# A change to a kernel

A Trainium2 kernel in raw Bass. Each change is traced through the code before it is run; then its result is given, and at the end why.

## The inputs

From the reference program:

~~~python
D_MODEL = 1024
BATCH = 1
SEQ = 512
DEPTH = 2
PLE_DIM = 256
HEAD_DIM = 64
DA_HEADS = 4
DA_V = 2 * HEAD_DIM
DA_QK = DA_HEADS * 2 * HEAD_DIM
DA_WIDTH = DA_HEADS * DA_V
MLA_HEADS = 8
MLA_NOPE = 64
MLA_ROPE = 32
MLA_V = 64
MLA_Q_RANK = 256
MLA_KV_RANK = 128
MLA_WIDTH = MLA_HEADS * MLA_V
SW_HEADS = 8
SW_KV_HEADS = 2
SW_GROUP = SW_HEADS // SW_KV_HEADS
SW_WINDOW = 128
SW_WIDTH = SW_HEADS * HEAD_DIM
N_BRANCHES = 3
REL_BUCKETS = 32
REL_MAX_DIST = 128
BIAS_HEADS = DA_HEADS + SW_HEADS
Q_BLOCK = 128
ROPE_THETA = 10000.0
EPS = 1e-6
NEG = -1e30
IN_SIZES = (DA_QK, DA_QK, DA_WIDTH, DA_WIDTH,
            MLA_Q_RANK, MLA_KV_RANK, MLA_ROPE, MLA_WIDTH,
            SW_HEADS * HEAD_DIM, SW_KV_HEADS * HEAD_DIM, SW_KV_HEADS * HEAD_DIM, SW_WIDTH,
            N_BRANCHES * D_MODEL)
IN_TOTAL = sum(IN_SIZES)
N_A_LAYERS = DEPTH // 2
N_B_LAYERS = DEPTH - N_A_LAYERS
RMS_EPS = 1e-6
RET_HEADS = D_MODEL // 256
RET_QK_DIM = D_MODEL // RET_HEADS
RET_CHUNK = 128
def setup_inputs(seed=0):
    out = dict(first_inputs(seed))
    for name, value in second_inputs(seed + 1).items():
        if name != "x":
            out[name + "_2"] = value
    return out
def setup_inputs(seed=0):
    import zlib
    import numpy as np
    out = dict(_drawn_inputs(seed))
    spreads = {}
    factors = {'mla_q_norm': 3.226,
     'sw_sinks': 3.552,
     'ret_gn_gain_2': 4.827,
     'kv_norm_2': 5.278,
     'norm_mix_post_2': 4.051,
     'norm_ffn_pre_2': 3.164,
     'norm_ffn_post_2': 4.727,
     'ffn_conv_b_2': 4.657}
    for name, (base, spread) in spreads.items():
        noise = np.random.default_rng([zlib.crc32(name.encode()), seed]).standard_normal(out[name].shape)
        drawn = base * np.exp(spread * noise) if base else spread * noise
        out[name] = __import__('jax').numpy.asarray(drawn.astype(out[name].dtype))
    for name, factor in factors.items():
        out[name] = (out[name] * factor).astype(out[name].dtype)
    return out
~~~

## The kernel

This version passes the check below. Parts that the changes do not touch are left out, as marked.

~~~python
import math
from contextlib import ExitStack, contextmanager
import numpy as np
import concourse.bass as bass
from concourse import mybir
F32 = mybir.dt.float32
F32R = mybir.dt.float32r
I32 = mybir.dt.int32
ALU = mybir.AluOpType
ACT = mybir.ActivationFunctionType
P = 128
SEQ = 512
QT = SEQ // P
D = 1024
KT = D // P
# ... lines 16 to 31 left out
S0, TURN, OUTB = 4, 6, 7
# ... lines 33 to 79 left out
class Tally:
# ... lines 81 to 85 left out
    def up(self, name, n=1):
        self.k[name] = self.k.get(name, 0) + n
    def add(self, name, n):
        self.up(name, n)
        return n
    def one(self, name):
        return self.add(name, 1)
    def at(self, name, plus=0):
        value = self.base.get(name, 0) + self.k.get(name, 0) + plus
        assert not isinstance(value, int) or value > 0, (name, value)
        return value
# ... lines 97 to 103 left out
        before, c0 = dict(self.k), self.c
# ... lines 105 to 169 left out
def two_stacks_kernel(nc, d, out):
    scratch = nc.dram_tensor("bias_vectors", (2, BHEADS, RV), F32, kind="Internal").ap()
    copies = nc.dram_tensor("bias_copies", (BHEADS, P, RV), F32, kind="Internal").ap()
    with ExitStack() as ctx:
        sems = {n: ctx.enter_context(nc.semaphore(n)) for n in SEMAPHORES}
# ... lines 175 to 178 left out
        HH = sb("h_hi", [P, KT, SEQ], F32R)
        HL = sb("h_lo", [P, KT, SEQ], F32R)
# ... lines 181 to 187 left out
        RSTD = sb("rstd", [P, SEQ])
        RSTD2 = sb("rstd2", [P, SEQ])
        VAR = sb("var", [P, SEQ])
        TA = sb("ta", [P, SEQ])
        TB = sb("tb", [P, SEQ])
        TC = sb("tc", [P, SEQ])
# ... lines 194 to 197 left out
        def at(name, shape, offset, dt=F32):
            size = int(np.prod(shape[1:])) * 4
            assert offset + size <= arena_bytes, (name, offset + size, arena_bytes)
            return nc.alloc_sbuf_tensor_at(name, shape, dt, offset=base + offset)
# ... lines 202 to 212 left out
        QNH = at("qn_hi", [P, 2, SEQ], o, F32R)
        QNL = at("qn_lo", [P, 2, SEQ], o + 2 * T1, F32R)
        KNH = at("kvn_hi", [P, 1, SEQ], o + 4 * T1, F32R)
        KNL = at("kvn_lo", [P, 1, SEQ], o + 5 * T1, F32R)
        KR = at("k_rope", [P, SEQ], o + 6 * T1)
        CK = at("c_k", [P, SEQ], o + 7 * T1)
        CV = at("c_v", [P, QT, P], o + 8 * T1)
        LQ = at("lat_q", [P, 3, SEQ], o + 9 * T1)
# ... lines 221 to 227 left out
        SS = [at(f"probs{n}", [P, SEQ], o + (13 + n) * T1) for n in range(4)]
# ... lines 229 to 279 left out
        def gain(name, k=0):
            c = GAINS[name] + k
            return G[:, c:c + 1]
        banks = [ctx.enter_context(nc.psum_tensor(f"bank{b}", [P, SEQ], F32)) for b in range(8)]
        block = ctx.enter_context(nc.Block())
        @block.sync
        def _(sp):
            t = Tally(sp)
            for dst, src in ((X[:], d["x_t"]), (G[:], d["gains"]), (COLS[:], d["columns"]), (ID[:], d["ident"]),
# ... lines 289 to 293 left out
                sp.dma_start(dst, src).then_inc(sems["loaded"], t.add("loaded", 16))
            def load(w, width, i):
# ... lines 296 to 299 left out
                sp.dma_start(RAW[slot][:, 0:width * P], src).then_inc(sems[f"raw{slot}"], t.add(f"raw{slot}", 16))
# ... lines 301 to 311 left out
            sp.dma_start(out, X[:]).then_inc(sems["stored"], t.add("stored", 16))
            sp.wait_ge(sems["stored"], t.at("stored"))
        @block.gpsimd
        def _(pool):
# ... lines 316 to 320 left out
            def fetch(dst, src):
                pool.dma_start(dst, src).then_inc(sems["stage_loads"], t.add("stage_loads", 16))
            t.up("scratch", 32)
            pool.wait_ge(sems["scratch"], t.at("scratch"))
            for h in range(BHEADS):
                pool.dma_start(copies[h], scratch[0 if h < 4 else 1, h:h + 1, :].to_broadcast([P, RV])).then_inc(sems["spread"], t.add("spread", 16))
# ... lines 327 to 329 left out
            for h in range(4):
                pool.dma_start(BDA[:, h, :], window(h, P - 1, SEQ)).then_inc(sems["biased"], t.add("biased", 16))
            for h in range(8):
                pool.dma_start(BSW[:, h % 4, h // 4 * 2 * P:(h // 4 + 1) * 2 * P],
                        window(4 + h, SEQ // 2 + P - 1, 2 * P)).then_inc(sems["biased"], t.add("biased", 16))
# ... lines 335 to 389 left out
        MLA_TILES = ((1, 0, 1, 2), (2, 0, 2, 3), (2, 1, 2, 3), (3, 0, 2, 4), (3, 1, 2, 4), (0, 0, 2, 4), (0, 1, 2, 4),
                     (1, 0, 1, 4))
        @block.tensor
        def _(pe):
            t = Tally(pe)
            class Programs:
# ... lines 396 to 402 left out
                def setup(self):
# ... lines 404 to 407 left out
                    t.up("operand")
                    pe.wait_ge(sems["operand"], t.at("operand"))
# ... lines 410 to 414 left out
                    t.up("operand", 2)
                def products(self, bank, tile, width, hi, lo, k, start, stop):
                    slot = t.c % RING
                    w = slice(tile * P, (tile + 1) * P)
                    pe.matmul(banks[bank][:], WH[slot][:, w], hi[:, k, :], start=start, stop=False)
                    pe.matmul(banks[bank][:], WH[slot][:, w], lo[:, k, :], start=False, stop=False)
                    return pe.matmul(banks[bank][:], WL[slot][:, w], hi[:, k, :], start=False, stop=stop)
# ... lines 422 to 425 left out
                    ins.then_inc(sems["chunk_done"], t.one("chunk_done"))
# ... lines 427 to 429 left out
                    pe.wait_ge(sems["evicted"], t.at("evicted", LBANKS - of))
                def whole(self, bank, hi=HH, lo=HL, of=LBANKS, fresh=False):
                    self.bank_free(of)
                    self.begin()
                    for k in range(KT):
                        if fresh:
                            pe.wait_ge(sems["operand"], t.at("operand", k + 1 - KT))
                        ins = self.products(bank, k, 8, hi, lo, k, k == 0, k == KT - 1)
                    self.finish(ins)
                def some(self, bank, k, of):
# ... lines 440 to 442 left out
                    ins = self.products(bank, k, 8, HH, HL, k, k == 0, k == KT - 1)
                    if k == KT - 1:
                        self.finish(ins)
                def sums(self, bank, n, src, name="squared"):
                    for k in range(n):
                        t.up(name)
                        pe.wait_ge(sems[name], t.at(name))
                        ins = pe.matmul(banks[bank][:], ONES[:], src(k), start=(k == 0), stop=(k == n - 1))
                    ins.then_inc(sems["summed"], t.one("summed"))
                def prenorm(self, sq):
                    self.sums(OUTB, KT, lambda k: sq[:, k, :])
                def postnorm(self, m):
                    pe.matmul(banks[OUTB][:], ONES[:], TC[:], start=True, stop=True).then_inc(sems["summed"], t.one("summed"))
                def turn_v(self, src, bank=TURN):
                    for b in range(QT):
                        ins = pe.transpose(banks[bank][:, b * P:(b + 1) * P], src[:, b * P:(b + 1) * P], ID[:])
                    ins.then_inc(sems["v_turned"], t.one("v_turned"))
                def latents(self, l):
                    t.up("operand", KT)
                    for j in range(7):
# ... lines 463 to 474 stand in the diff
                        r = slice(64 * m, 64 * m + 64)
                        keys = CK if kind == "sw" else AK
                        t.up("scored")
                        pe.wait_ge(sems["scored"], t.at("scored"))
                        q = slice(i * P, (i + 1) * P)
                        kk = slice(kb * P, (kb + n) * P)
                        o_ = banks[S0 + m][:, 0:n * P]
                        ins = pe.matmul(o_, AQ[r, q], keys[r, kk], start=True, stop=(kind != "mla"))
                        if kind == "mla":
                            rr = slice(64 * m, 64 * m + ROPE)
                            ins = pe.matmul(o_, AR[rr, q], KR[rr, kk], start=False, stop=True)
                        ins.then_inc(sems["s_ready"], t.one("s_ready"))
                    def t_unit(u, i):
                        _, n = key_blocks(kind, i)
# ... lines 489 to 492 left out
                        for b in range(n):
                            ins = pe.transpose(banks[TURN][:, b * P:(b + 1) * P], SS[u % 4][:, b * P:(b + 1) * P], ID[:])
                        ins.then_inc(sems["turned"], t.one("turned"))
                    def pv_unit(n_unit, i, m, more=False):
# ... lines 497 to 499 left out
                        for b in range(n):
# ... lines 501 to 504 left out
                            ins = pe.matmul(banks[OUTB][r, i * P:(i + 1) * P], v, PT[n_unit % 2][:, b * P:(b + 1) * P],
                                            start=(b == 0), stop=(b == n - 1))
                        ins.then_inc(sems["pv_done"], t.one("pv_done"))
                    def mla_tile(n):
                        bank, k, of_k, of = MLA_TILES[n]
                        hi, lo = (KNH, KNL) if of_k == 1 else (QNH, QNL)
# ... lines 511 to 514 left out
                        ins = self.products(bank, n, 8, hi, lo, k, k == 0, k == of_k - 1)
                        if n == 7:
                            self.finish(ins)
                        elif k == of_k - 1:
                            ins.then_inc(sems["part_done"], t.one("part_done"))
                    def project(first, last):
                        for n in range(first, last):
                            if kind == "sw":
                                self.some(n // 8, n % 8, 2)
                            elif n < 8:
# ... lines 525 to 529 left out
                            pe.wait_ge(sems["evicted"], t.at("evicted", LBANKS))
                        else:
                            pe.wait_ge(sems["evicted"], t.at("evicted", LBANKS - 1))
# ... lines 533 to 536 left out
                            pe.wait_ge(sems["evicted"], t.at("evicted", LBANKS - ahead))
# ... lines 538 to 548 left out
                    def body(it):
                        more = not isinstance(it, int) or it < 3
                        t.up("o_used")
                        if kind == "da":
                            t.up("sum_used")
                            for i in range(QT):
# ... lines 555 to 557 left out
                                elif more:
                                    pe.wait_ge(sems["evicted"], t.at("evicted", LBANKS - 1))
# ... lines 560 to 576 left out
                            pe.wait_ge(sems["evicted"], t.at("evicted", LBANKS))
                            self.sums(3, 1, lambda k: TA[:])
# ... lines 579 to 584 left out
                                    pe.wait_ge(sems["evicted"], t.at("evicted", LBANKS - (kind == "sw")))
# ... lines 586 to 612 left out
                def linear(self, parts, hi, lo, m, g, src=None):
                    if src is not None:
                        t.up("operand", KT)
                    def body(it):
                        for j in range(2):
# ... lines 618 to 621 left out
                            for c in range(parts):
                                self.begin()
                                n = WIDTH[t.c]
                                for k in range(n):
                                    if src is not None and isinstance(it, int) and it + j == 0:
                                        pe.wait_ge(sems["operand"], t.at("operand", k + 1 - KT))
# ... lines 628 to 630 left out
                def ple(self, l):
                    self.postnorm(M1)
                    t.up("operand", 10)
                    def body(it):
                        for j in range(2):
# ... lines 636 to 638 left out
                            for k in range(KT):
                                if first:
                                    pe.wait_ge(sems["operand"], t.at("operand", k + 1 - 10))
                                self.products(2 * j, k, 10, HH, HL, k, k == 0, k == KT - 1)
                            if first:
                                pe.wait_ge(sems["operand"], t.at("operand"))
# ... lines 645 to 658 left out
                def retention(self):
                    t.up("operand", KT)
                    def body(h):
# ... lines 662 to 666 left out
                            pe.wait_ge(sems["evicted"], t.at("evicted", LBANKS - later))
# ... lines 668 to 677 left out
                        for kt in range(QT):
                            if kt >= 2:
                                t.up("operand")
                                pe.wait_ge(sems["operand"], t.at("operand"))
# ... lines 682 to 689 left out
                        pe.wait_ge(sems["operand"], t.at("operand"))
# ... lines 691 to 709 left out
                def dilated(self):
                    def tiles_of(par, x, ks, fresh=0):
                        hi, lo = (H2H, H2L) if x % 3 == 0 else (HH, HL)
# ... lines 713 to 715 left out
                        for k in ks:
                            if fresh:
                                pe.wait_ge(sems["operand"], t.at("operand", k + 1 + fresh))
# ... lines 719 to 721 left out
                    def post(x, begun):
                        if x % 3 < 2:
                            t.up("operand")
                            pe.wait_ge(sems["operand"], t.at("operand"))
# ... lines 726 to 729 left out
                            pe.matmul(banks[DAUX][:], PERM[:], (TA, TB)[x % 3][:], start=True, stop=True).then_inc(sems["swapped"], t.one("swapped"))
                            t.up("rotated")
                        else:
                            pe.wait_ge(sems["evicted"], t.at("evicted", LBANKS - begun))
# ... lines 734 to 754 left out
                    def pv_unit(par, u):
# ... lines 756 to 761 left out
                        for g in range(3):
                            kb, n = key_blocks("sw" if g == 0 else "da", i)
                            for b in range(n):
                                ins = pe.matmul(banks[OUTB][r, i * P:(i + 1) * P], DVT[par][:, g, kb + b, 64 * m:64 * m + 64],
# ... lines 766 to 789 left out
                    t.up("operand", 2 * KT)
# ... lines 791 to 806 left out
        def _(act):
# ... lines 808 to 818 left out
            def std():
                t.up("var_ready")
                act.wait_ge(sems["var_ready"], t.at("var_ready"))
                act.activation(VAR[:], VAR[:], ACT.Sqrt).then_inc(sems["std_ready"], t.one("std_ready"))
            def squares(n, src, dst):
                for k in range(n):
                    act.activation(dst(k), src(k), ACT.Square).then_inc(sems["squared"], t.one("squared"))
            class Programs:
# ... lines 827 to 833 left out
                def setup(self):
                    act.sem_inc(sems["pt_copied"], 1)
                    hi_part()
                    t.up("operand")
                    t.up("var_ready")
                    act.wait_ge(sems["var_ready"], t.at("var_ready"))
                    act.activation(SIN[:], TA[:], ACT.Sin).then_inc(sems["std_ready"], t.one("std_ready"))
                    act.activation(COS[:], TB[:], ACT.Sin).then_inc(sems["std_ready"], t.one("std_ready"))
# ... lines 842 to 844 left out
                    t.up("operand", 2)
                    act.wait_ge(sems["operand"], t.at("operand"))
                    act.dma_start(scratch[0], RVF[:]).then_inc(sems["scratch"], t.add("scratch", 16))
                    act.dma_start(scratch[1], RVW[:]).then_inc(sems["scratch"], t.add("scratch", 16))
                    act.wait_ge(sems["scratch"], t.at("scratch"))
                    t.up("small")
                def prenorm(self, targets, sq, updated=False):
                    for n, (hi, lo, g) in enumerate(targets):
                        for k in range(KT):
                            if updated:
                                t.up("x_ready")
                                act.wait_ge(sems["x_ready"], t.at("x_ready"))
                            act.activation(hi[:, k, :], X[:, k, :], ACT.Copy, scale=gain(g, k)).then_inc(sems["operand_hi"], t.one("operand_hi"))
                        if n == 0:
                            squares(KT, lambda k: X[:, k, :], lambda k: sq[:, k, :])
                def postnorm(self, m):
                    std()
                    if m is not M1 and STAGES[self.stage - 1].startswith("postffn"):
                        t.up("x_ready", KT)
                def v_out(self, dst, bank=TURN):
                    t.up("v_turned")
                    act.wait_ge(sems["v_turned"], t.at("v_turned"))
                    act.copy(dst, banks[bank][:].rearrange("p (b k) -> p b k", b=QT)).then_inc(sems["v_token"], t.one("v_token"))
                def latents(self, l):
# ... lines 869 to 882 stand in the diff
                        t.up("scored")
                        act.wait_ge(sems["scored"], t.at("scored", CREDITS["scored"]))
                        if kind == "sw":
                            act.activation(sm(ES + u), sm(ST + m), ACT.Exp, bias=sm(NM + u)).then_inc(sems["act_step"], t.one("act_step"))
                        act.activation(SS[u % 4][:, 0:n * P], SS[u % 4][:, 0:n * P], ACT.Exp, bias=sm(NM + u), accum_out=sm(DEN + u)).then_inc(sems["exped"], t.one("exped"))
                    def c_unit(n_unit, i):
                        _, n = key_blocks(kind, i)
                        t.up("turned")
                        act.wait_ge(sems["turned"], t.at("turned", CREDITS["turned"]))
                        t.up("pv_done")
                        act.wait_ge(sems["pv_done"], t.at("pv_done"))
                        act.copy(PT[n_unit % 2][:, 0:n * P], banks[TURN][:, 0:n * P]).then_inc(sems["pt_copied"], t.one("pt_copied"))
                    def silu():
                        t.up("z_ready")
                        act.wait_ge(sems["z_ready"], t.at("z_ready"))
                        act.activation(TC[:], (NZ if kind == "mla" else TC)[:], ACT.Silu).then_inc(sems["gate"], t.one("gate"))
# ... lines 899 to 906 left out
                    def body(it):
                        more = not isinstance(it, int) or it < 3
                        t.up("o_used")
                        if kind == "da":
# ... lines 911 to 921 left out
                            act.activation(TA[:], banks[OUTB][:], ACT.Square).then_inc(sems["squared"], t.one("squared"))
                            if more:
                                self.v_out(VT[:], VBANK)
                            std()
# ... lines 926 to 939 left out
                def gates(self, l):
                    def body(it):
                        for j in range(6):
# ... lines 943 to 945 left out
                            T_ = (TA, TB)[j % 2]
                            act.activation(T_[:], T_[:], ACT.Sigmoid).then_inc(sems["gate"], t.one("gate"))
                    t.turns(4, body)
                def linear(self, parts, hi, lo, m, g, src=None):
                    if src is not None:
                        for k in range(KT):
                            act.copy(hi[:, k, :], src[:, k, :]).then_inc(sems["operand_hi"], t.one("operand_hi"))
                    def body(it):
                        for j in range(2):
# ... lines 955 to 958 left out
                            act.activation((TA, TB)[j][:], banks[j][:], ACT.Square).then_inc(sems["m_squared"], t.one("m_squared"))
                    t.turns(4, body)
                def ple(self, l):
# ... lines 962 to 966 left out
                    def body(it):
                        for j in range(2):
                            hi_part()
                            t.up("chunk_done")
                            act.wait_ge(sems["chunk_done"], t.at("chunk_done", CREDITS["chunk_done"]))
                            act.activation((TA, TB)[j][:], banks[2 * j][:], ACT.Sigmoid).then_inc(sems["gate"], t.one("gate"))
                    t.k["chunk_done"] = t.c - 1
                    t.up("operand", 10)
                    t.turns(4, body)
                def ffn_up(self, l):
                    self.postnorm(M2)
                    self.prenorm([(HH, HL, f"ffnpre{l}")], SQ2, True)
                    def body(it):
                        for j in range(2):
                            hi_part()
                            if j == 0:
                                t.once(it, std)
# ... lines 984 to 1009 left out
                            act.activation(RSQ[:, e, :], RY[:, e, :], ACT.Square).then_inc(sems["squared"], t.one("squared"))
# ... lines 1011 to 1066 left out
        def _(dve):
# ... lines 1068 to 1078 left out
            def signal(name):
                dve.sem_inc(sems[name], 1)
                t.up(name)
            def chunk():
                t.up("chunk_done")
                dve.wait_ge(sems["chunk_done"], t.at("chunk_done", CREDITS["chunk_done"]))
            def split(hi, lo, src):
                dve.tensor_copy(hi, src).then_inc(sems["dve_step"], t.one("dve_step"))
                dve.wait_ge(sems["dve_step"], t.at("dve_step"))
                dve.tensor_tensor(lo, src, hi.bitcast(F32), ALU.subtract).then_inc(sems["dve_step"], t.one("dve_step"))
                dve.wait_ge(sems["dve_step"], t.at("dve_step"))
            def rstd(bank, n, dst=RSTD):
                t.up("summed")
                dve.wait_ge(sems["summed"], t.at("summed"))
                dve.tensor_scalar(VAR[:], banks[bank][:], 1.0 / n, EPS, ALU.mult, ALU.add).then_inc(sems["var_ready"], t.one("var_ready"))
                t.up("std_ready")
                dve.wait_ge(sems["std_ready"], t.at("std_ready"))
                dve.reciprocal(dst[:], VAR[:]).then_inc(sems["dve_step"], t.one("dve_step"))
                dve.wait_ge(sems["dve_step"], t.at("dve_step"))
            class Programs:
# ... lines 1099 to 1105 left out
                def setup(self):
                    for n, c in (("lo_done", RING), ("evicted", LBANKS), ("scored", 2), ("o_used", 1), ("sum_used", 1)):
                        dve.sem_inc(sems[n], c)
                    dve.memset(ONES[:], 1.0).then_inc(sems["dve_step"], t.one("dve_step"))
                    dve.wait_ge(sems["dve_step"], t.at("dve_step"))
# ... lines 1111 to 1113 left out
                    dve.memset(TAB[BUCKETS:BUCKETS + 1, :], 1.0).then_inc(sems["operand"], t.one("operand"))
                    dve.wait_ge(sems["operand"], t.at("operand"))
                    dve.tensor_copy(ANG[:], POSI[:]).then_inc(sems["dve_step"], t.one("dve_step"))
                    dve.wait_ge(sems["dve_step"], t.at("dve_step"))
                    dve.tensor_scalar(ANG[:], ANG[:], COLS[:, 0:1], None, ALU.mult).then_inc(sems["dve_step"], t.one("dve_step"))
                    dve.wait_ge(sems["dve_step"], t.at("dve_step"))
                    dve.tensor_scalar(TC[:], ANG[:], 1.0 / (2 * math.pi), None, ALU.mult).then_inc(sems["dve_step"], t.one("dve_step"))
                    dve.wait_ge(sems["dve_step"], t.at("dve_step"))
                    dve.tensor_scalar(TC[:], TC[:], MAGIC, None, ALU.add).then_inc(sems["dve_step"], t.one("dve_step"))
                    dve.wait_ge(sems["dve_step"], t.at("dve_step"))
                    dve.tensor_scalar(TC[:], TC[:], -MAGIC, None, ALU.add).then_inc(sems["dve_step"], t.one("dve_step"))
                    dve.wait_ge(sems["dve_step"], t.at("dve_step"))
                    for part in (TWO_PI_A, TWO_PI_B, TWO_PI_C):
                        dve.scalar_tensor_tensor(ANG[:], TC[:], -part, ANG[:], ALU.mult, ALU.add).then_inc(sems["dve_step"], t.one("dve_step"))
                        dve.wait_ge(sems["dve_step"], t.at("dve_step"))
                    dve.tensor_scalar(TB[:], ANG[:], math.pi / 2, None, ALU.add).then_inc(sems["dve_step"], t.one("dve_step"))
                    dve.wait_ge(sems["dve_step"], t.at("dve_step"))
                    dve.tensor_scalar(TC[:], TB[:], math.pi, -2 * math.pi, ALU.is_gt, ALU.mult).then_inc(sems["dve_step"], t.one("dve_step"))
                    dve.wait_ge(sems["dve_step"], t.at("dve_step"))
                    dve.tensor_tensor(TB[:], TB[:], TC[:], ALU.add).then_inc(sems["dve_step"], t.one("dve_step"))
                    dve.wait_ge(sems["dve_step"], t.at("dve_step"))
                    dve.tensor_scalar(TB[:], TB[:], 3.1415925, -3.1415925, ALU.min, ALU.max).then_inc(sems["dve_step"], t.one("dve_step"))
                    dve.wait_ge(sems["dve_step"], t.at("dve_step"))
                    dve.tensor_scalar(TA[:], ANG[:], 3.1415925, -3.1415925, ALU.min, ALU.max).then_inc(sems["var_ready"], t.one("var_ready"))
                    t.up("std_ready", 2)
                    dve.wait_ge(sems["std_ready"], t.at("std_ready"))
                    dve.tensor_scalar(SIN[:], SIN[:], COLS[:, 1:2], None, ALU.mult).then_inc(sems["dve_step"], t.one("dve_step"))
                    dve.wait_ge(sems["dve_step"], t.at("dve_step"))
                    for l in range(DEPTH):
                        for a in range(2):
                            ins = dve.tensor_tensor_reduce(TC[:, 0:HEAD], LAM[:, l, 2 * a, :], LAM[:, l, 2 * a + 1, :], 1.0, 0.0,
                                                           ALU.mult, ALU.add, sm(MX + 2 * l + a))
# ... lines 1146 to 1148 left out
                                ins.then_inc(sems["dve_step"], t.one("dve_step"))
                                dve.wait_ge(sems["dve_step"], t.at("dve_step"))
                    t.up("std_ready")
                    dve.wait_ge(sems["std_ready"], t.at("std_ready"))
                    for l in range(DEPTH):
                        dve.tensor_tensor(sm(LAMC + l), sm(DEN + 2 * l + 1), sm(DEN + 2 * l), ALU.subtract).then_inc(sems["dve_step"], t.one("dve_step"))
                        dve.wait_ge(sems["dve_step"], t.at("dve_step"))
                        dve.tensor_scalar(sm(LAMC + l), sm(LAMC + l), -LAM_INIT[l], None, ALU.add).then_inc(sems["dve_step"], t.one("dve_step"))
                        dve.wait_ge(sems["dve_step"], t.at("dve_step"))
                        dve.tensor_scalar(sm(SUBG + l), gain(f"subln{l}"), 1.0 - LAM_INIT[l], None, ALU.mult).then_inc(sems["dve_step"], t.one("dve_step"))
                        dve.wait_ge(sems["dve_step"], t.at("dve_step"))
                    t.up("small")
                    dve.wait_ge(sems["small"], t.at("small"))
                    for n, dst in enumerate((RVF, RVW)):
                        dve.tensor_copy(dst[:, 0:RV // 2], banks[2 * n][0:BHEADS, 0:RV // 2]).then_inc(sems["dve_step"], t.one("dve_step"))
                        dve.wait_ge(sems["dve_step"], t.at("dve_step"))
                        dve.tensor_copy(dst[:, RV // 2:RV], banks[2 * n + 1][0:BHEADS, 0:RV // 2]).then_inc(sems["operand"], t.one("operand"))
                        dve.wait_ge(sems["operand"], t.at("operand"))
                def lo_tile(self, k, hi, lo, g=None):
                    t.up("operand_hi")
                    dve.wait_ge(sems["operand_hi"], t.at("operand_hi"))
                    if g is None:
                        ins = dve.tensor_tensor(lo[:, k, :], X[:, k, :], hi[:, k, :].bitcast(F32), ALU.subtract)
                    else:
                        ins = dve.scalar_tensor_tensor(lo[:, k, :], X[:, k, :], gain(g, k), hi[:, k, :].bitcast(F32), ALU.mult, ALU.subtract)
                    ins.then_inc(sems["operand"], t.one("operand"))
                def prenorm(self, targets):
                    for hi, lo, g in targets:
                        for k in range(KT):
                            self.lo_tile(k, hi, lo, g)
                def postnorm(self, m, target=None):
                    rstd(OUTB, D)
                    for k in range(KT + 3):
                        if k < KT:
                            dve.tensor_tensor(m[:, k, :], m[:, k, :], RSTD[:], ALU.mult).then_inc(sems["dve_step"], t.one("dve_step"))
                        if 0 < k <= KT:
                            dve.wait_ge(sems["dve_step"], t.at("dve_step", -1 if k < KT else 0))
                            dve.tensor_tensor(X[:, k - 1, :], X[:, k - 1, :], m[:, k - 1, :], ALU.add).then_inc(sems["x_ready"], t.one("x_ready"))
                        if target is not None and k >= 3:
                            dve.wait_ge(sems["x_ready"], t.at("x_ready", -2 if k < KT + 1 else 0))
# ... lines 1189 to 1194 stand in the diff
                            rstd(OUTB, D)
# ... lines 1196 to 1217 stand in the diff
                        t.up("biased", 16 * BHEADS)
                        dve.wait_ge(sems["biased"], t.at("biased"))
                def attention(self, kind, l):
                    scale = float((HEAD + ROPE) ** -0.5) if kind == "mla" else float(HEAD ** -0.5)
                    branch = ("da", "mla", "sw").index(kind)
                    def u1(u):
                        i, m = UNITS[u]
                        _, n = key_blocks(kind, i)
                        w = n * P
                        t.up("s_ready")
                        dve.wait_ge(sems["s_ready"], t.at("s_ready"))
                        if kind == "da":
                            if m == 0:
                                t.up("turned")
                            dve.wait_ge(sems["turned"], t.at("turned", CREDITS["turned"] - 2))
# ... lines 1233 to 1240 left out
                        dve.tensor_tensor_reduce(SS[u % 4][:, 0:w], banks[S0 + m][:, 0:w], bias, 1.0, LOWEST, ALU.add, ALU.max, sm(MX + u)).then_inc(sems["dve_step"], t.one("dve_step"))
                        dve.wait_ge(sems["dve_step"], t.at("dve_step"))
# ... lines 1243 to 1247 left out
                    def u2(u):
# ... lines 1249 to 1252 left out
                        if kind == "sw":
                            dve.tensor_tensor(sm(DEN + u), sm(DEN + u), sm(ES + u), ALU.add).then_inc(sems["dve_step"], t.one("dve_step"))
                            dve.wait_ge(sems["dve_step"], t.at("dve_step"))
                        dve.reciprocal(sm(RC1 + u), sm(DEN + u)).then_inc(sems["dve_step"], t.one("dve_step"))
                        dve.wait_ge(sems["dve_step"], t.at("dve_step"))
                        S_ = SS[u % 4][:, 0:w]
                        if kind != "da":
                            dve.tensor_scalar(S_, S_, sm(RC1 + u), None, ALU.mult).then_inc(sems["probs"], t.one("probs"))
                        elif m == 1:
                            dve.tensor_scalar(S_, S_, sm(RC1 + u), sm(LAMC + l), ALU.mult, ALU.mult).then_inc(sems["dve_step"], t.one("dve_step"))
                            dve.wait_ge(sems["dve_step"], t.at("dve_step"))
                            F_ = SS[(u - 1) % 4][:, 0:w]
                            dve.scalar_tensor_tensor(F_, F_, sm(RC1 + u - 1), S_, ALU.mult, ALU.add).then_inc(sems["probs"], t.one("probs"))
                    def evict(dst, bank, s=None):
                        if s is None:
                            dve.tensor_tensor(dst, banks[bank][:], RSTD[:], ALU.mult).then_inc(sems["evicted"], t.one("evicted"))
                            dve.wait_ge(sems["evicted"], t.at("evicted", CREDITS["evicted"]))
                        else:
                            dve.scalar_tensor_tensor(dst, banks[bank][:], s, RSTD[:], ALU.mult, ALU.mult).then_inc(sems["evicted"], t.one("evicted"))
                            dve.wait_ge(sems["evicted"], t.at("evicted", CREDITS["evicted"]))
# ... lines 1273 to 1275 left out
                            dve.tensor_scalar(BT[:], src, 1.0, None, ALU.mult).then_inc(sems["dve_step"], t.one("dve_step"))
                    def sinks(it):
                        if kind == "sw":
                            dve.tensor_scalar(sm(ST, 2), SM[:, bass.ds(SINK + 2 * it, 2)], 1.0, None, ALU.mult).then_inc(sems["dve_step"], t.one("dve_step"))
                            dve.tensor_scalar(sm(NST, 2), SM[:, bass.ds(SINK + 2 * it, 2)], -1.0, None, ALU.mult).then_inc(sems["dve_step"], t.one("dve_step"))
# ... lines 1281 to 1283 left out
                    def mla_evict(n):
# ... lines 1285 to 1287 left out
                        elif n == 1:
                            part()
                            dve.tensor_copy(VF[:], banks[1][:]).then_inc(sems["evicted"], t.one("evicted"))
                        elif n == 2:
                            part()
                            dve.tensor_scalar(AQ[:], banks[2][:], scale, None, ALU.mult).then_inc(sems["evicted"], t.one("evicted"))
                        elif n == 3:
                            part()
                            dve.scalar_tensor_tensor(AR[:], banks[3][:], scale, COS[:], ALU.mult, ALU.mult).then_inc(sems["evicted"], t.one("evicted"))
                        elif n == 4:
                            part()
                            dve.scalar_tensor_tensor(TA[:], banks[0][:], scale, SIN[:], ALU.mult, ALU.mult).then_inc(sems["evicted"], t.one("evicted"))
                            dve.wait_ge(sems["evicted"], t.at("evicted", CREDITS["evicted"]))
                            dve.tensor_tensor(AR[:], AR[:], TA[:], ALU.add).then_inc(sems["dve_step"], t.one("dve_step"))
                            dve.wait_ge(sems["dve_step"], t.at("dve_step"))
                        else:
                            chunk()
                            dve.tensor_copy(AK[:], banks[1][:]).then_inc(sems["evicted"], t.one("evicted"))
                    def gate_tile():
                        if kind != "mla":
                            chunk()
                            evict(TC[:], 3 if kind == "da" else 1)
                        signal("z_ready")
# ... lines 1311 to 1319 left out
                    t.up("v_turned", 0 if kind == "sw" else 4)
# ... lines 1321 to 1338 left out
                        dve.wait_ge(sems["evicted"], t.at("evicted", CREDITS["evicted"]))
                    first_units()
                    gate_tile()
                    def body(it):
# ... lines 1343 to 1389 left out
                        dve.tensor_tensor(TB[:], banks[OUTB][:], TC[:], ALU.mult).then_inc(sems["o_used"], t.one("o_used"))
# ... lines 1391 to 1393 left out
                        if kind == "da":
                            rstd(3, P, RSTD2)
                            signal("sum_used")
                            dve.scalar_tensor_tensor(TB[:], TB[:], sm(SUBG + l), RSTD2[:], ALU.mult, ALU.mult).then_inc(sems["dve_step"], t.one("dve_step"))
                            dve.wait_ge(sems["dve_step"], t.at("dve_step"))
# ... lines 1399 to 1401 left out
                def gates(self, l):
                    def body(it):
                        for j in range(6):
# ... lines 1405 to 1410 left out
                            if b == 0:
                                dve.tensor_tensor(TC[:], T_[:], banks[g + 1][:], ALU.mult).then_inc(sems["evicted"], t.one("evicted"))
                                dve.wait_ge(sems["evicted"], t.at("evicted", CREDITS["evicted"]))
                            else:
                                dve.tensor_tensor(T_[:], T_[:], banks[g + 1][:], ALU.mult).then_inc(sems["evicted"], t.one("evicted"))
                                dve.wait_ge(sems["evicted"], t.at("evicted", CREDITS["evicted"]))
                                dve.tensor_tensor(TC[:], TC[:], T_[:], ALU.add).then_inc(sems["dve_step"], t.one("dve_step"))
# ... lines 1418 to 1422 left out
                def linear(self, parts, hi, lo, m, g, src=None):
                    if src is not None:
                        for k in range(KT):
                            t.up("operand_hi")
                            dve.wait_ge(sems["operand_hi"], t.at("operand_hi"))
                            dve.tensor_tensor(lo[:, k, :], src[:, k, :], hi[:, k, :].bitcast(F32), ALU.subtract).then_inc(sems["operand"], t.one("operand"))
                    dve.memset(TC[:], 0.0).then_inc(sems["dve_step"], t.one("dve_step"))
                    dve.wait_ge(sems["dve_step"], t.at("dve_step"))
                    def body(it):
                        for j in range(2):
# ... lines 1433 to 1442 left out
                            dve.tensor_tensor(TC[:], TC[:], (TA, TB)[j][:], ALU.add).then_inc(sems["dve_step"], t.one("dve_step"))
                            dve.wait_ge(sems["dve_step"], t.at("dve_step"))
                    t.turns(4, body)
                def ple(self, l):
# ... lines 1447 to 1449 left out
                    for k in range(2):
                        dve.tensor_copy(PH[:, k, :], PX[:, k, :]).then_inc(sems["dve_step"], t.one("dve_step"))
                        dve.wait_ge(sems["dve_step"], t.at("dve_step"))
                        dve.tensor_tensor(PL[:, k, :], PX[:, k, :], PH[:, k, :].bitcast(F32), ALU.subtract).then_inc(sems["operand"], t.one("operand"))
                        dve.wait_ge(sems["operand"], t.at("operand"))
                    def body(it):
                        for j in range(2):
# ... lines 1457 to 1464 left out
                            dve.tensor_tensor(xn, xn, T_[:], ALU.add).then_inc(sems["dve_step"], t.one("dve_step"))
                            dve.wait_ge(sems["dve_step"], t.at("dve_step"))
                    t.turns(4, body)
                def ffn_up(self, l):
# ... lines 1469 to 1472 left out
                    def body(it):
                        for j in range(2):
# ... lines 1475 to 1483 left out
                            dve.tensor_scalar(CO[j][:], GE[j][:, 0:SEQ], conv(0), conv(3), ALU.mult, ALU.add).then_inc(sems["dve_step"], t.one("dve_step"))
                            dve.wait_ge(sems["dve_step"], t.at("dve_step"))
                            dve.scalar_tensor_tensor(CO[j][:], GE[j][:, 1:SEQ + 1], conv(1), CO[j][:], ALU.mult, ALU.add).then_inc(sems["dve_step"], t.one("dve_step"))
                            dve.wait_ge(sems["dve_step"], t.at("dve_step"))
                            dve.scalar_tensor_tensor(CO[j][:], GE[j][:, 2:SEQ + 2], conv(2), CO[j][:], ALU.mult, ALU.add).then_inc(sems["gate_in"], t.one("gate_in"))
                            lo_part()
                            chunk()
                            dve.tensor_tensor(TA[:], banks[2 * j + 1][:], RSTD[:], ALU.mult).then_inc(sems["evicted"], t.one("evicted"))
# ... lines 1492 to 1494 left out
                            dve.tensor_tensor(TA[:], TA[:], GL[j][:], ALU.mult).then_inc(sems["dve_step"], t.one("dve_step"))
# ... lines 1496 to 1499 left out
                def retention(self):
# ... lines 1501 to 1503 left out
                    def body(h):
                        for dst, b in ((RQ, 0), (RK, 2)):
                            for a in range(2):
# ... lines 1507 to 1510 left out
                                dve.tensor_tensor((TA, TB)[a][:], banks[b + a][:], RSTD[:], ALU.mult).then_inc(sems["evicted"], t.one("evicted"))
                                dve.wait_ge(sems["evicted"], t.at("evicted", CREDITS["evicted"]))
                            dve.tensor_tensor(dst[:, 0, :], TA[:], RC[:], ALU.mult).then_inc(sems["dve_step"], t.one("dve_step"))
                            dve.wait_ge(sems["dve_step"], t.at("dve_step"))
                            dve.tensor_tensor(TC[:], TB[:], RS[:], ALU.mult).then_inc(sems["dve_step"], t.one("dve_step"))
                            dve.wait_ge(sems["dve_step"], t.at("dve_step"))
                            dve.tensor_tensor(dst[:, 0, :], dst[:, 0, :], TC[:], ALU.subtract).then_inc(sems["rotated"], t.one("rotated"))
                            dve.wait_ge(sems["rotated"], t.at("rotated"))
                            dve.tensor_tensor(dst[:, 1, :], TB[:], RC[:], ALU.mult).then_inc(sems["dve_step"], t.one("dve_step"))
                            dve.wait_ge(sems["dve_step"], t.at("dve_step"))
                            dve.tensor_tensor(TC[:], TA[:], RS[:], ALU.mult).then_inc(sems["dve_step"], t.one("dve_step"))
                            dve.wait_ge(sems["dve_step"], t.at("dve_step"))
                            dve.tensor_tensor(dst[:, 1, :], dst[:, 1, :], TC[:], ALU.add).then_inc(sems["rotated"], t.one("rotated"))
                            dve.wait_ge(sems["rotated"], t.at("rotated"))
                        for j in range(4):
# ... lines 1526 to 1528 left out
                            if j:
                                dve.wait_ge(sems["v_turned"], t.at("v_turned", -1))
                            dve.tensor_tensor(RVF2[:], banks[j][:], RSTD[:], ALU.mult).then_inc(sems["evicted"], t.one("evicted"))
                        for kt in range(QT):
# ... lines 1533 to 1536 left out
                            dve.tensor_tensor(RP[:, kt, kt * P:SEQ], banks[S0 + kt % 2][:, 0:n], dec, ALU.mult).then_inc(sems["operand"], t.one("operand"))
# ... lines 1538 to 1546 left out
                        dve.tensor_scalar(VAR[:], banks[S0][:], 1.0 / RET_V, None, ALU.mult).then_inc(sems["dve_step"], t.one("dve_step"))
# ... lines 1548 to 1557 left out
                        for e in range(4):
                            gn = G[:, bass.ds(GAINS["gn"] + 4 * h + e, 1)]
                            dve.scalar_tensor_tensor(TC[:], RY[:, e, :], gn, RSTD2[:], ALU.mult, ALU.mult).then_inc(sems["dve_step"], t.one("dve_step"))
# ... lines 1561 to 1563 left out
                            dve.tensor_tensor(TC[:], TC[:], RP[:, e, :], ALU.mult).then_inc(sems["dve_step"], t.one("dve_step"))
# ... lines 1565 to 1568 left out
                def dilated(self):
# ... lines 1570 to 1572 left out
                    def evict(par, x):
                        chunk()
                        g, bank = x // 3, banks[dil_bank(par, x)]
                        if x % 3 == 0:
                            dve.scalar_tensor_tensor(TA[:], bank[:], float(HEAD ** -0.5), RSTD[:], ALU.mult, ALU.mult).then_inc(sems["evicted"], t.one("evicted"))
                        else:
                            dve.tensor_tensor((TB if x % 3 == 1 else DF)[:], bank[:], RSTD[:], ALU.mult).then_inc(sems["evicted"], t.one("evicted"))
# ... lines 1580 to 1584 left out
                    def rotate(par, x):
# ... lines 1586 to 1588 left out
                        dve.tensor_tensor(TC[:], banks[DAUX][:], DS[:], ALU.mult).then_inc(sems["dve_step"], t.one("dve_step"))
                        dve.wait_ge(sems["dve_step"], t.at("dve_step"))
                        dve.tensor_tensor(dst, dst, TC[:], ALU.add).then_inc(sems["rotated"], t.one("rotated"))
                    def u1(u):
# ... lines 1593 to 1599 left out
                        for g in range(3):
# ... lines 1601 to 1603 left out
                            dve.tensor_tensor_reduce(DP[u % 2][:, at_:at_ + w], banks[DSCORES[g]][:, 0:w],
                                    DM[g][:, full - w:full], 1.0, LOWEST, ALU.add, ALU.max, sm((MX, RC1, ES)[g] + u)).then_inc(sems["dve_step"], t.one("dve_step"))
# ... lines 1606 to 1619 left out
                    def pair(par, more, it):
# ... lines 1621 to 1639 left out
                        dve.tensor_scalar(DO[:, z, :].rearrange("p o n -> p (o n)"), banks[OUTB][:], 1.0, None, ALU.mult).then_inc(sems["o_used"], t.one("o_used"))
# ... lines 1641 to 1759 left out
~~~

## The check

Each version is built for the chip and then run in the instruction-level simulator with its race detector on. The run must end, and the outputs must be finite and agree with the reference within bounds. A version can fail by a data race, a semaphore race, a deadlock, NaN or inf, wrong values, a read of memory that it has not written, or a refusal by the build. The simulator fills memory that was never written with NaN and refuses most reads of bytes that still belong to an earlier tile.

## Change 1, to the kernel above

~~~diff
--- before.py
+++ after.py
@@ -463,12 +463,13 @@
                         self.whole(j % LBANKS, fresh=(j == 0))
                         if j == 0:
                             self.prenorm(SQ1)
+                        elif j == 4:
+                            self.sums(OUTB, 2, lambda k: SS[k][:])
+                            self.sums(S0, 1, lambda k: SS[2][:])
                     pe.wait_ge(sems["evicted"], t.at("evicted", LBANKS))
                     self.turn_v(VF)
                     t.up("v_token")
                     t.up("operand")
-                    self.sums(OUTB, 2, lambda k: SS[k][:])
-                    self.sums(S0, 1, lambda k: SS[2][:])
                 def attention(self, kind, l):
                     def s_unit(i, m):
                         kb, n = key_blocks(kind, i)
@@ -869,14 +870,13 @@
                     self.prenorm([(HH, HL, f"pre{l}")], SQ1)
                     for j in range(7):
                         hi_part()
-                        if j == 0:
+                        if j == 2:
+                            t.up("operand", KT + 1)
+                            act.wait_ge(sems["operand"], t.at("operand"))
+                            squares(3, lambda k: LQ[:, k, :], lambda k: SS[k][:])
+                        elif j in (0, 4, 5):
                             std()
                     self.v_out(CV[:])
-                    t.up("operand")
-                    act.wait_ge(sems["operand"], t.at("operand"))
-                    squares(3, lambda k: LQ[:, k, :], lambda k: SS[k][:])
-                    std()
-                    std()
                 def attention(self, kind, l):
                     def e_unit(u, m):
                         _, n = key_blocks(kind, UNITS[u][0])
@@ -1189,6 +1189,12 @@
                             self.lo_tile(k - 3, *target)
                 def latents(self, l):
                     self.prenorm([(HH, HL, f"pre{l}")])
+                    def latent(bank, n, k, name, hi, lo):
+                        rstd(bank, n * P, RSTD2)
+                        for a in range(n):
+                            dve.scalar_tensor_tensor(TC[:], LQ[:, k + a, :], gain(name, a), RSTD2[:], ALU.mult, ALU.mult).then_inc(sems["dve_step"], t.one("dve_step"))
+                            dve.wait_ge(sems["dve_step"], t.at("dve_step"))
+                            split(hi[:, a, :], lo[:, a, :], TC[:])
                     for j, dst in enumerate((LQ[:, 0, :], LQ[:, 1, :], LQ[:, 2, :], TA[:], TB[:], CK[:], VF[:])):
                         lo_part()
                         if j == 0:
@@ -1196,22 +1202,19 @@
                         chunk()
                         dve.tensor_tensor(dst, banks[j % LBANKS][:], RSTD[:], ALU.mult).then_inc(sems["evicted"], t.one("evicted"))
                         dve.wait_ge(sems["evicted"], t.at("evicted", CREDITS["evicted"]))
+                        if j == 2:
+                            signal("operand")
+                        elif j == 4:
+                            latent(OUTB, 2, 0, f"mlaq{l}", QNH, QNL)
+                        elif j == 5:
+                            latent(S0, 1, 2, f"mlakv{l}", KNH, KNL)
+                    t.up("v_turned")
                     dve.tensor_tensor(TA[:], TA[:], COS[:], ALU.mult).then_inc(sems["dve_step"], t.one("dve_step"))
                     dve.wait_ge(sems["dve_step"], t.at("dve_step"))
                     dve.tensor_tensor(TB[:], TB[:], SIN[:], ALU.mult).then_inc(sems["dve_step"], t.one("dve_step"))
                     dve.wait_ge(sems["dve_step"], t.at("dve_step"))
-                    dve.tensor_tensor(KR[:], TA[:], TB[:], ALU.add).then_inc(sems["operand"], t.one("operand"))
-                    dve.wait_ge(sems["operand"], t.at("operand"))
-                    t.up("v_turned")
-                    rstd(OUTB, 2 * P, RSTD2)
-                    for k in range(2):
-                        dve.scalar_tensor_tensor(TA[:], LQ[:, k, :], gain(f"mlaq{l}", k), RSTD2[:], ALU.mult, ALU.mult).then_inc(sems["dve_step"], t.one("dve_step"))
-                        dve.wait_ge(sems["dve_step"], t.at("dve_step"))
-                        split(QNH[:, k, :], QNL[:, k, :], TA[:])
-                    rstd(S0, P, RSTD2)
-                    dve.scalar_tensor_tensor(TA[:], LQ[:, 2, :], gain(f"mlakv{l}"), RSTD2[:], ALU.mult, ALU.mult).then_inc(sems["dve_step"], t.one("dve_step"))
+                    dve.tensor_tensor(KR[:], TA[:], TB[:], ALU.add).then_inc(sems["dve_step"], t.one("dve_step"))
                     dve.wait_ge(sems["dve_step"], t.at("dve_step"))
-                    split(KNH[:, 0, :], KNL[:, 0, :], TA[:])
                     t.up("stage_loads", 128)
                     dve.wait_ge(sems["stage_loads"], t.at("stage_loads"))
                     if l == 0:
~~~

### Trace

1. The diff, hunk by hunk.
 - PE `latents`: the sums into OUTB (bank 7, from SS[0], SS[1]) and S0 (bank 4, from SS[2]) move from after `turn_v` to after the chunk j=4. Semaphores `squared`, `summed`.
 - ACT `latents`: the `operand` wait and the three squares LQ to SS move to j=2. The count becomes `KT + 1` instead of 1. The two later `std()` calls move to j=4 and j=5, ahead of `v_out`.
 - DVE: a helper `latent` is added, using TC, RSTD2, LQ, QNH/QNL, KNH/KNL.
 - DVE loop: `signal("operand")` at j=2, `latent(OUTB, ...)` at j=4, `latent(S0, ...)` at j=5.
 - DVE tail: the KR add now increments `dve_step`, not `operand`, and the old latent block is gone.

2. Does the number of `operand` increments per call change? Before, DVE gave KT=8 from `lo_tile` and 1 from the KR add, 9 in all. Now it gives 8 from `lo_tile` and 1 from `signal`, also 9. PE counts `t.up("operand", KT)` and a final `t.up("operand")`, also 9. Its printed waits in `whole` are only for j=0, with values base+1 to base+8, and DVE makes those increments in program order. The PE count stands.

3. Does the signal at j=2 prove that LQ is written? Evictions 0, 1 and 2 write LQ[:,0], LQ[:,1] and LQ[:,2]. Each is followed by `dve.wait_ge(sems["evicted"], t.at("evicted", CREDITS["evicted"]))`. The `sem_inc` therefore runs after completed writes, and does not depend on dispatch order. The PSUM page of the Trainium skill warns that a sequencer increment by itself does not wait for earlier engine work; the wait in front of it supplies that here.

4. Is ACT's wait value exact? Setup counts 1+2=3 on ACT, and the printed DVE setup increments `operand` once for TAB and twice for RVF/RVW, also 3. In layer 0 ACT then waits for 3+9=12, which only the signal completes.
 The old ACT code counted 1 where 9 were made. That was harmless, because `v_out` first waited on `v_turned`, which follows PE's wait for all evictions. That cover is now gone, so the wait has to be exact in layer 1 too.

5. Which other stages raise `operand` between the two `latents` calls? `ple` counts 10 on ACT, matching 8 `lo_tile` increments and 2 for PL.
 `linear` with `src` would add 8 uncounted. But ACT's `linear` begins `act.copy(hi[:, k, :], src[:, k, :])` with no wait, while ACT `gates` ends with a sigmoid that precedes DVE's use of it. A `src` made by `gates` would have no wait of its own inside ACT's `linear`, so the linear that follows `gates` is likely not a `src` user.
 `ffn_up` adds 8 through `lo_tile` from `postnorm(m, target)`. ACT's counting for it, if any, lies in the left-out lines 984 to 1009; `ple` places its own such count after `body`, just before `t.turns`. If `ffn_up` runs between the two `latents` calls and nothing there counts them, layer 1's wait would be eight too low and the squares could read LQ early. The printed lines do not settle this, and it remains the main risk.

6. Does the PE get stuck at j=4? The trip by hand:
 - ACT j=2 runs `hi_part` first, then waits for the signal. DVE's j=2 eviction needs chunk 2, whose hi part is already issued.
 - ACT squares LQ, giving `squared` +3, then goes on to `hi_part` for j=3 and j=4.
 - PE finishes whole(4) and needs `squared` at KT+1, KT+2 and KT+3. All are made at ACT's j=2.
 - DVE j=4 does `lo_part`, chunk and eviction, then `rstd(OUTB)`: it waits for `summed` number 2 and makes `var_ready`. ACT j=4 runs `hi_part` then `std()`, which answers with `std_ready`.
 - DVE j=5 likewise: ACT's `hi_part` for j=5 precedes its `std()`, so DVE's `lo_part` is fed before `rstd(S0)`.
 - The last trip j=6 has `hi_part` only. Then PE waits for evictions, turns VF, and ACT runs `v_out`.
 Whether `hi_part` works one chunk ahead (setup calls it once) or not, it precedes each wait of the same trip. No cycle appears.

7. Do the three `std()` calls pair with the three `rstd` calls? ACT has them at j=0, 4, 5. DVE has one at j=0 (OUTB, D), one at j=4 and one at j=5. VAR is rewritten only after the previous `reciprocal` was waited for through `dve_step`. The pairing is one to one.

8. Are the PSUM banks free? OUTB was read by `rstd(OUTB, D)` at DVE j=0. PE's new write to it waits on `squared` from ACT, which waited on the j=2 signal, which follows that read. S0=4 is used in `latents` only by its own sum. Chunks use `j % LBANKS`, and with OUTB=7, S0=4, TURN=6 the reads by `rstd` touch banks whose sums are complete: `summed` hangs on the last matmul of each group, and the TensorE page has matmuls completing in program order. Both groups begin with `start=True`.

9. Why TC, and is it free? TA and TB now hold the j=3 and j=4 projections until the KR arithmetic, so the old scratch TA would have destroyed the j=3 projection. TC is written, waited for by `dve_step`, split into hi and lo, and `split` ends on a wait before the next write. The gain index `gain(name, a)` gives 0 and 1 for mlaq and 0 for mlakv, while LQ uses `k + a` = 0, 1 and 2. Values match the old code.
 RSTD2 receives the latent statistic, so RSTD survives for evictions j=5 and j=6.

10. Could an arena alias be overwritten early? SS starts at offset 13·T1, LQ covers 9 to 11, CK is 7, CV is 8, and QNH to KNL cover 0 to 5. None of these overlap. Where SQ1 lies is left out, but its readers, PE's `prenorm(SQ1)` sums, finish before DVE's j=0 `rstd` passes, and both SS at j=2 and QNH at j=4 come later. HH and HL, still read by chunks 5 and 6, are allocated outside the arena by `sb`.

11. Does any later reader miss the changed KR signal? KR, QNH and KNH are finished by DVE, with waits, before DVE enters `attention` and makes any eviction or score that releases PE there. DVE's first SS writes in attention follow `summed`, which follows PE's reads of SS. These are ordered.

12. Operands stay legal: PSUM is read by DVE, one PSUM input in each `tensor_scalar`, ACT squares go SBUF to SBUF, and shapes equal the removed ones. The riskiest new access is ACT's read of LQ at j=2, now guarded only by `act.wait_ge(sems["operand"], t.at("operand"))`. The signal and `KT + 1` close it exactly in layer 0; layer 1 depends on left-out lines: whether `ffn_up` runs between the two `latents` calls and, if so, whether ACT counts it. Everything printed agrees, so the forecast is a pass, with a data race on LQ in layer 1 as the alternative.

Verdict before the run: it passes the check (chance of passing: 64 in 100).

### Result

The version passed the check.

## Why change 1 passed

A near version failed with a data race:

~~~text
RaceCondition: Single-core race (core 0)
READ(lat_q_65) without proper synchronization with prior op WRITE(lat_q_65) which is DVE instruction #47, but this READ is only synchronized with DVE instructions through #45.
Prior Instruction I-17033 : DVE TensorTensor wait:S[chunk_done]>=3 out=[dt.float32@lat_q_65_set:[[1536, 128], [1, 512]]] in=[dt.float32@bank0_set:[[512, 128], [1, 512]], dt.float32@rstd_set:[[512, 128], [1, 512]]] op=AluOpType.mult  update:S[evicted]++1
[cut]
~~~

From that version to this one:

~~~diff
--- before.py
+++ after.py
@@ -872,5 +872,5 @@
                         hi_part()
                         if j == 2:
-                            t.up("operand")
+                            t.up("operand", KT + 1)
                             act.wait_ge(sems["operand"], t.at("operand"))
                             squares(3, lambda k: LQ[:, k, :], lambda k: SS[k][:])
~~~

The riskiest access is ACT's early read of LQ at j=2, `squares(3, lambda k: LQ[:, k, :], ...)`. In the old order ACT reached it after `v_out`, whose wait on `v_turned` follows PE's wait for the evictions, so an undercounted `operand` wait did no harm.

After the move only `act.wait_ge(sems["operand"], t.at("operand"))` protects it. DVE raises `operand` eight times in `lo_tile`, then once by `signal("operand")` after the third eviction has been waited for, so the wait must ask for KT + 1 = 9 more than before. `t.up("operand", KT + 1)` does that.

The near version has `t.up("operand")`, one instead of nine, so its wait can be met by `lo_tile` increments. Its message fits: the unsynchronized read is of `lat_q`, the prior write is the DVE multiply that waited for `chunk_done` at 3, reads `bank0` and writes 512 elements per partition of `lat_q`; the 1536 is the step from one partition to the next, 3 × 512, and no offset is shown. Bank 0 is the bank of j=0, so the message fits the eviction into LQ[:, 0, :], one of the three LQ evictions that the signal follows.

The rule, that a semaphore wait must count every increment made before the one it needs when nothing else covers the access, comes from the code and is confirmed by the message.

On a chip. No chip run of this version is shown, and a pass in the simulator leaves that open.

The trace in hindsight. The forecast was right. Steps 3 and 4 decided it: the signal follows completed evictions, and the wait counts all nine increments. Step 5 left open whether ACT's count for `ffn_up` lies in left-out lines; the pass settles for the simulator that LQ is ordered before the layer 1 read as well. Step 5's dismissal of `linear` with `src` after `gates` was an inference, and step 6's view of `hi_part` and step 10's placement of SQ1 also rested on unprinted lines; the run showed no deadlock or race there.

To carry over. When a semaphore wait is moved ahead of another wait that used to cover it, recount every increment made before the needed one, since an undercount that was harmless becomes a race.
